# A change to a kernel

A Trainium2 kernel in raw Bass. Each change is traced through the code before it is run; then its result is given, and at the end why.

## The inputs

From the reference program:

~~~python
D_MODEL = 2048
BATCH = 1
SEQ = 256
DEPTH = 1
CHUNK = 64
EPS = 1e-6
ATTN_HEADS = 16
ATTN_KV_HEADS = 2
ATTN_HEAD_DIM = 64
ATTN_GROUP = ATTN_HEADS // ATTN_KV_HEADS
ATTN_WIDTH = ATTN_HEADS * ATTN_HEAD_DIM
ATTN_KV_WIDTH = ATTN_KV_HEADS * ATTN_HEAD_DIM
WINDOW = 128
WINDOW_CHUNKS = WINDOW // CHUNK
HG_WIDTH = D_MODEL - ATTN_WIDTH
HG_EXPAND = 128
HG_HEADS = HG_WIDTH // HG_EXPAND
HG_KEY_DIM = HG_EXPAND
HG_VAL_DIM = HG_WIDTH // HG_HEADS
HG_KEY_WIDTH = HG_HEADS * HG_KEY_DIM
D_MIX = ATTN_WIDTH + HG_WIDTH
D_FF = 5632
CONV_WIDTH = 3
SPLIT_SIZES = (ATTN_WIDTH, ATTN_KV_WIDTH, ATTN_KV_WIDTH, HG_KEY_WIDTH, HG_KEY_WIDTH, HG_WIDTH, HG_WIDTH)
SPLIT_POINTS = tuple(int(s) for s in np.cumsum(SPLIT_SIZES)[:-1])
D_IN_PROJ = int(sum(SPLIT_SIZES))
kernel_name = "hybrid_swa_hgrn2_convffn"
_drawn_inputs = setup_inputs
def setup_inputs(seed: int = 0) -> dict:
    key = jax.random.key(seed)
    ks = jax.random.split(key, 16)
    nrm = jax.random.normal
    return {
        "x": nrm(ks[0], (BATCH, SEQ, D_MODEL), jnp.float32),
        "attn_norm": 1.0 + 0.02 * nrm(ks[1], (DEPTH, D_MODEL), jnp.float32),
        "w_in": nrm(ks[2], (DEPTH, D_MODEL, D_IN_PROJ), jnp.float32) * D_MODEL ** -0.5,
        "q_norm": 1.0 + 0.02 * nrm(ks[3], (DEPTH, ATTN_HEAD_DIM), jnp.float32),
        "k_norm": 1.0 + 0.02 * nrm(ks[4], (DEPTH, ATTN_HEAD_DIM), jnp.float32),
        "attn_sinks": 0.5 * nrm(ks[5], (DEPTH, ATTN_HEADS), jnp.float32),
        "hg_lb_logits": 0.5 * nrm(ks[6], (DEPTH + 1, HG_KEY_WIDTH), jnp.float32),
        "hg_norm": 1.0 + 0.02 * nrm(ks[7], (DEPTH, HG_VAL_DIM), jnp.float32),
        "w_out": nrm(ks[8], (DEPTH, D_MIX, D_MODEL), jnp.float32) * D_MIX ** -0.5,
        "ffn_norm": 1.0 + 0.02 * nrm(ks[9], (DEPTH, D_MODEL), jnp.float32),
        "w_ffn_up": nrm(ks[10], (DEPTH, D_MODEL, 2 * D_FF), jnp.float32) * D_MODEL ** -0.5,
        "ffn_conv_w": nrm(ks[11], (DEPTH, CONV_WIDTH, 2 * D_FF), jnp.float32) * CONV_WIDTH ** -0.5,
        "ffn_conv_b": 0.01 * nrm(ks[12], (DEPTH, 2 * D_FF), jnp.float32),
        "w_ffn_down": nrm(ks[13], (DEPTH, D_FF, D_MODEL), jnp.float32) * D_FF ** -0.5,
    }
def setup_inputs(seed=0):
    import zlib
    import numpy as np
    out = dict(_drawn_inputs(seed))
    spreads = {}
    factors = {'attn_norm': 3.967,
     'q_norm': 8.0,
     'k_norm': 8.0,
     'attn_sinks': 8.0,
     'hg_norm': 6.236,
     'ffn_norm': 11.593,
     'ffn_conv_b': 24.499}
    for name, (base, spread) in spreads.items():
        noise = np.random.default_rng([zlib.crc32(name.encode()), seed]).standard_normal(out[name].shape)
        drawn = base * np.exp(spread * noise) if base else spread * noise
        out[name] = __import__('jax').numpy.asarray(drawn.astype(out[name].dtype))
    for name, factor in factors.items():
        out[name] = (out[name] * factor).astype(out[name].dtype)
    return out
~~~

## The kernel

This version passes the check below. Parts that the changes do not touch are left out, as marked.

~~~python
import concourse.bass as bass
from concourse import mybir
from contextlib import ExitStack
F32 = mybir.dt.float32
F32R = mybir.dt.float32r
I32 = mybir.dt.int32
ACT = mybir.ActivationFunctionType
ALU = mybir.AluOpType
AX = mybir.AxisListType.X
P = 128
D_MODEL, SEQ, CHUNK = 2048, 256, 64
EPS = 1e-6
# ... lines 13 to 18 left out
RING = 4
# ... lines 20 to 23 left out
GT = 512
Q_GROUPS = HEADS * HEAD_DIM // GC
# ... lines 26 to 38 left out
OUT_GROUPS = D_MODEL // GT
COLUMN_TILES = [slice(0, HALF), slice(HALF, P)]
NARROW_TILES = [slice(k, k + NARROW) for k in range(0, P, NARROW)]
CHUNKS = KT // 4
Q_F0 = 1 + Q_GROUPS
QUADS_OUT = KT // 8
Q_OUT = Q_F0 + 4 * PAIRS
Q_UP = Q_OUT + QUADS_OUT * OUT_GROUPS
# ... lines 47 to 59 stand in the diff
K_PAIR_AT = [[SEVEN_ORDER[SEVEN_AT[pair].index(at)] if at in SEVEN_AT[pair] else SEVENS + EIGHT_AT[pair].index(at)
              for at in range(QUADRUPLES)] for pair in range(COLUMN_PAIRS)]
ADDED_BEHIND = (23, "a")
MERGE_BEHIND = [(22, "a"), (43, "b")]
OLD_RING = 4
SLOTS = 4
SMALL_SLOT = SLOTS - 1
def slots_in_turn():
    slot_of, turn = [None] * OLD_RING, 0
    for kind in KINDS[OLD_RING:]:
        if kind in "CD":
            slot_of.append(SMALL_SLOT)
        else:
            slot_of.append(turn % SMALL_SLOT)
            turn += 1
# ... lines 75 to 81 stand in the diff
G_DOWN = G_UP + 2 * UP_GROUPS
KEYS = 2 * P
PENALTIES = 12
FAR = -1e34
ROW = P * 4
EXP_MAX = 2.0 ** 62
FORGET_MIN = 2.0 ** -63
def hybrid_layer(nc, x, attn_norm, w_in, q_norm, k_norm, sinks, lb_logits, hg_norm, w_out,
                 ffn_norm, w_up, conv_w, conv_b, w_down, out):
    ctx = ExitStack()
    with ctx:
        def sb(name, shape, dt=F32):
            return ctx.enter_context(nc.sbuf_tensor(name, shape, dt))
        def sem(name):
            return ctx.enter_context(nc.semaphore(name))
# ... lines 97 to 128 left out
        partial_of_p7 = nc.alloc_sbuf_tensor_at("partial_of_p7", [P, GT], F32, offset=consts_start)[:, :]
        assert consts_start + GT * 4 <= nc.sbuf_base
# ... lines 131 to 165 left out
        C = sb_at(place, "C", [P, 2, 2, SEQ])
# ... lines 167 to 216 left out
        sums_in_dram = nc.dram_tensor("s_parked", (P, PARKED_SUMS * 2 * 3 * P), F32)
        sums_in_dram_v = sums_in_dram.ap().rearrange("p (s n m) -> p s n m", n=2, m=3 * P)
        x2 = sb_at(list(small), "x2", [P, TT, 2 * GT])
        def sb_blocks(name, first, n, dt=F32):
            return sb_at([hs_region[0] + first * GT * 4, nc.sbuf_base], name, [P, n, GT], dt)
        def raw_and_lo(name, first, n):
            return sb_blocks(name, first, n), sb_blocks(name + "_lo", first, n, F32R)
        slots = [raw_and_lo("slot0", 0, 7), raw_and_lo("slot1", 7, 7), raw_and_lo("slot2", 32, 7)]
# ... lines 225 to 232 stand in the diff
        loaded = [sem(f"loaded{i}") for i in range(RING)]
        units_hi = sem("units_hi")
        units_split = sem("units_split")
        units_used = sem("units_used")
        groups_evacuated = sem("groups_evacuated")
        x_loaded = [sem(f"x_loaded{t}") for t in range(TT)]
# ... lines 239 to 279 left out
        o_made, o_squared, o_ln, o_rs = sem("o_made"), sem("o_squared"), sem("o_ln"), sem("o_rs")
        o_gated, o_turned, hg_hi, hg_lo = sem("o_gated"), sem("o_turned"), sem("hg_hi"), sem("hg_lo")
        u_cleared, tap2, tap1, tap0 = sem("u_cleared"), sem("tap2"), sem("tap1"), sem("tap0")
        silu_a, ab_made, gated_hi, gated_lo = (
            sem("silu_a"), sem("ab_made"), sem("gated_hi"), sem("gated_lo"))
        summed_step, s_made, s_rounded, s_split = (
            sem("summed_step"), sem("s_made"), sem("s_rounded"), sem("s_split"))
# ... lines 287 to 292 stand in the diff
        partial_copied, partial_step, q5_added, merged = (
            sem("partial_copied"), sem("partial_step"), sem("q5_added"), sem("merged"))
        banks_merged = sem("banks_merged")
        bank_done, out_added = sem("bank_done"), sem("out_added")
        stored = sem("stored")
        w_in_v = w_in.rearrange("(k p) n -> p k n", p=P)
        w_ig_v = w_in[:, COL_HI:COL_HG + HG_HEADS * HG_DIM].rearrange("(k p) (a n) -> p k a n", p=P, a=2)
# ... lines 300 to 312 left out
        banks_att = [high_banks if quad % 2 else low_banks for quad in range(Q_F0 + 1)]
# ... lines 314 to 322 left out
        IG_QUADS = [Q_F0 + 4 * j + c for j in range(PAIRS) for c in (2, 3)]
        OF_I, OF_G = slice(0, GC), slice(GC, 2 * GC)
        CROSS, WITHIN = slice(P, 2 * P), 2 * P
        def loads_until(quad):
            if isinstance(quad, int):
                return quad + 1 + sum(q <= quad for q in IG_QUADS)
            return quad + 1 + len(IG_QUADS)
        def level_columns(l):
            return l // 4, (l % 4) * P
        def q_of(pair, at):
            return pair * QUADRUPLES + at
        def is_seven(pair, at):
# ... lines 335 to 340 stand in the diff
            return Q_DOWN * RING + sum(len(pieces_of(n)) for n in range(q)) + "abc".index(piece)
        def last_piece_in(q, piece, same_place, blocks):
            last = []
            for n in range(*blocks(q, piece).indices(7)):
                users = [piece_number(m, p) for m in range(OLD_RING, q) if same_place(m) for p in pieces_of(m)
                         if n in range(*blocks(m, p).indices(7))]
# ... lines 347 to 349 left out
        def raw_piece_before(q, piece):
            return last_piece_in(q, piece, lambda m: SLOT_OF[m] == SLOT_OF[q], raw_blocks_of)
        def hi_piece_before(q, piece):
            return last_piece_in(q, piece, lambda m: m % HI_SLOTS == q % HI_SLOTS, blocks_of)
        LAST_OLD = piece_number(OLD_RING - 1, "b")
        def blocks_of(q, piece):
            if is_seven(*divmod(q, QUADRUPLES)):
                return {"a": slice(0, 2), "b": slice(2, 5), "c": slice(5, 7)}[piece]
            if KINDS[q] in "Dd":
                return {"a": slice(3, 5), "b": slice(5, 7)}[piece]
            return {"a": slice(0, 2), "b": slice(5, 7)}[piece]
        def raw_blocks_of(q, piece):
            if SLOT_OF[q] == SMALL_SLOT:
                return {"a": slice(0, 2), "b": slice(2, 4)}[piece]
            return blocks_of(q, piece)
        def slot_of(q, piece, as_lo):
            if SLOT_OF[q] == SMALL_SLOT:
                return slot3["ab".index(piece)][as_lo][:, :, :]
            return slots[SLOT_OF[q]][as_lo][:, blocks_of(q, piece), :]
        def raw_of(q, piece):
            return slot_of(q, piece, 0)
        def lo_slot(q, piece):
            return slot_of(q, piece, 1)
        def hi_slot(q, piece):
            return hi_slots[q % HI_SLOTS][:, blocks_of(q, piece), :]
        def in_large_slot(q):
            return KINDS[q] in "cd"
        def loaded_of(q, piece):
            return (four_loaded if in_large_slot(q) else down_loaded)[piece][SLOT_OF[q]]
        def down_loads(q):
            n = sum(is_seven(*divmod(m, QUADRUPLES)) + 1 for m in range(OLD_RING, q + 1)
                    if SLOT_OF[m] == SLOT_OF[q] and in_large_slot(m) == in_large_slot(q))
# ... lines 382 to 384 left out
        def wait_until_used(engine, number):
            engine.wait_ge(units_used, number + 1 + RING)
# ... lines 387 to 395 left out
        def bank_p7(pair):
            return sums_of[1 - pair][3]
        def out_columns(pair, b):
            return slice((2 * pair + b) * GT, (2 * pair + b + 1) * GT)
        def out_both(pair):
            return slice(2 * pair * GT, 2 * (pair + 1) * GT)
# ... lines 402 to 408 stand in the diff
        AS_MERGED = [(1, 0), (0, 0), (0, 1), (1, 1)]
        LAST_BANKS = [(b, t) for b in range(2) for t in range(TT)]
        def halves(ap, width):
            v = ap.rearrange("p (n two w) -> p n two w", two=2, w=width)
            return v[:, :, 0, :], v[:, :, 1, :]
        block = ctx.enter_context(nc.Block())
        @block.sync
        def _(sp):
            def load_unit(quad, i, view, row, rows_n, col, cols_n):
                sp.wait_ge(units_split, quad * RING + i + 1)
                sp.dma_start(raw[:, i, :].rearrange("p (k n) -> p k n", k=rows_n),
# ... lines 420 to 423 left out
            for t in range(TT):
                sp.dma_start(xt[:, t, :], x_v[:, t, :]).then_inc(x_loaded[t], 16)
            for half, loads in enumerate((half_loaded, loaded[0])):
                sp.dma_start(raw[:, 0, half * HALF_UNIT:(half + 1) * HALF_UNIT].rearrange("p (k n) -> p k n", k=2),
# ... lines 428 to 430 left out
            sp.dma_start(rows[LB:LB + 2 * HG_HEADS, 0, :], lb_logits.rearrange("l (h c) -> (l h) c", c=P))\
                .then_inc(small_loaded, 16)
            for i in range(2):
                c = slice(i * HEAD_DIM, (i + 1) * HEAD_DIM)
                sp.dma_start(rows[Q_GAIN:Q_GAIN + 1, 0, c], q_norm).then_inc(small_loaded, 16)
                sp.dma_start(rows[K_GAIN:K_GAIN + 1, 0, c], k_norm).then_inc(small_loaded, 16)
            sp.dma_start(rows[HG_GAIN:HG_GAIN + 1, 0, :], hg_norm).then_inc(small_loaded, 16)
            sp.dma_start(rows[0:N_CONV, 1, :], conv_b.rearrange("a (r c) -> (a r) c", c=P))\
                .then_inc(conv_loaded, 16)
            for tap in range(CONV):
                sp.dma_start(rows[0:N_CONV, 2 + tap, :],
                             conv_w[tap:tap + 1, :].rearrange("a (r c) -> (a r) c", c=P))\
                    .then_inc(conv_loaded, 16)
            sp.dma_start(sink[:, :], sinks.broadcast_to([P, HEADS])).then_inc(conv_loaded, 16)
            with sp.Fori(0, Q_GROUPS) as g:
                load_channels(g + 1, w_in_v, g * GC + COL_Q)
            def load_i_and_g(quad, j):
                for u in range(2 * RING):
                    q, i = quad + u // RING, u % RING
                    sp.wait_ge(units_split, q * RING + i + 1)
                    for k in range(2):
                        sp.dma_start(raw[:, i, k * GT:(k + 1) * GT].rearrange("p (a n) -> p a n", a=2),
                                     w_ig_v[:, 2 * u + k, :, bass.ds(j * GC, GC)]).then_inc(loaded[i], 16)
            load_channels(Q_F0, w_in_v, COL_HF)
            load_channels(Q_F0 + 1, w_in_v, COL_HQ)
            with sp.Fori(0, PAIRS - 1) as j:
                load_i_and_g(j * 4 + Q_F0 + 2, j)
                load_channels(j * 4 + Q_F0 + 4, w_in_v, j * GC + COL_HF + GC)
                load_channels(j * 4 + Q_F0 + 5, w_in_v, j * GC + COL_HQ + GC)
            load_i_and_g(Q_OUT - 2, PAIRS - 1)
            with sp.Fori(0, OUT_GROUPS) as n:
                for c in range(QUADS_OUT):
                    for i in range(RING):
                        load_unit(n * QUADS_OUT + Q_OUT + c, i, w_out_v, 8 * c + 2 * i, 2, n * GT, GT)
            with sp.Fori(0, UP_GROUPS) as g:
                load_channels(g * 2 + Q_UP, w_up_v, g * GC)
                load_channels(g * 2 + Q_UP + 1, w_up_v, g * GC + D_FF)
            def fetch_sums(pair):
                if pair == 0:
                    sp.wait_ge(gated_lo, UP_GROUPS)
                    sp.wait_ge(sum_parked, 16 * PARKED_SUMS)
                else:
                    sp.wait_ge(stored, 16)
                sp.dma_start(parked_sums[:, :, :, :, :].rearrange("p s n c m -> p (s n c m)").bitcast(F32),
                             sums_in_dram.ap()).then_inc(sums_back, 16)
            def fetch_x2(pair, part):
                if part == 0 and pair == 0:
                    sp.wait_ge(x2_parked, 16 * OUT_GROUPS)
                t, b = X2_PARTS[part]
                if part == X2_PARTS_APART:
                    wait_until_used(sp, piece_number(q_of(pair, SEVEN_AT[pair][LAST_PARKED_TURN]), "c"))
                sp.dma_start(x2[:, t, b * GT:(b + 1) * GT], parked_v[:, t, out_columns(pair, b)]).then_inc(x2_back, 16)
            def load_old(q):
                for r, piece in enumerate("ab"):
                    unit = piece_number(q, piece)
                    sp.wait_ge(units_split, unit + 1)
                    sp.dma_start(raw[:, unit % RING, :], w_down_v[:, 2 * K_PAIR_AT[0][q] + r, out_both(0)])\
                        .then_inc(loaded[unit % RING], 16)
            def wait_for_slot(q, piece):
                before = raw_piece_before(q, piece)
# ... lines 491 to 497 stand in the diff
                q, n = q_of(pair, at), K_PAIR_AT[pair][at]
                a_loaded, b_loaded = loaded_of(q, "a"), loaded_of(q, "b")
                wait_for_slot(q, "a")
                sp.dma_start(raw_of(q, "a")[:, 0, :], w_down_v[:, 2 * n, out_columns(pair, 1)]).then_inc(a_loaded, 16)
                sp.dma_start(raw_of(q, "a")[:, 1, :], u_sums_v[n, 1, :, pair, :]).then_inc(a_loaded, 16)
                wait_for_slot(q, "b")
# ... lines 504 to 509 stand in the diff
                    wait_for_slot(q, piece)
                    sp.dma_start(raw_of(q, piece).rearrange("p b m -> p (b m)"),
                                 w_down_v[:, 2 * K_PAIR_AT[pair][at] + r, out_both(pair)])\
                        .then_inc(loaded_of(q, piece), 16)
# ... lines 514 to 520 stand in the diff
                        continue
                    if is_seven(pair, at):
                        load_seven(pair, at)
                    else:
                        load_four(pair, at)
                    if at == SUMS_BACK_AT[pair]:
                        fetch_sums(pair)
                    for part in range(len(X2_PARTS)):
                        if at == X2_BACK_AT[pair][part]:
                            fetch_x2(pair, part)
        @block.gpsimd
        def _(pool):
            pool.sem_inc(units_split, RING)
            pool.sem_inc(units_used, RING)
# ... lines 535 to 567 left out
                                   ALU.mult).then_inc(penalties_made, 1)
            pool.wait_ge(dist_made, 4)
            for n in range(PENALTIES):
                make_penalty(n)
            pool.wait_ge(x_squared, 2 * TT)
            pool.memset(XK[:, :, :], 0.0).then_inc(xk_cleared, 1)
            for n in range(PENALTIES, HEADS):
# ... lines 575 to 593 stand in the diff
                .then_inc(gains_loaded, 16)
            act.dma_start(rows[KT:2 * KT, 0, :], ffn_norm.rearrange("a (r c) -> (a r) c", c=P))\
                .then_inc(second_gains_loaded, 16)
            act.preload_act_table_set("natural_log_exp_and_others")
            def make_hi(quad, i):
                act.wait_ge(loaded[i], loads_until(quad) * 16)
                act.wait_ge(units_used, quad * RING + i + 1)
                act.copy(w_hi[:, i, :], raw[:, i, :]).then_inc(units_hi, 1)
# ... lines 602 to 620 left out
            def first_hi(n):
                act.wait_ge(x_transposed, n + 1)
                high_parts_of_x(n, slice(P if n == 0 else 0, SEQ)).then_inc(h_hi, 1)
            def first_squares(t, half):
                c = slice(half * (D_MODEL // 2), (half + 1) * (D_MODEL // 2))
# ... lines 626 to 629 left out
            high_parts_of_x(0, slice(0, P)).then_inc(front_hi, 1)
            first_hi(0)
            act.wait_ge(loaded[0], loads_until(0) * 16)
            act.copy(w_hi[:, 0, HALF_UNIT:], raw[:, 0, HALF_UNIT:]).then_inc(units_hi, 1)
# ... lines 634 to 680 left out
            def copy_halves(quad, n, banks):
                act.wait_ge(units_used, (quad + 2) * RING)
                if n == 0:
                    act.wait_ge(k_normed, 1)
                elif n <= Q_GROUPS:
# ... lines 686 to 747 left out
            def q_slot(j, quad, attention_ends=False):
                sigmoid_exp(Q_F0 + 2 * j + 1, SG[:, :])
# ... lines 750 to 774 left out
            def i_slot(j, quad):
                sigmoid_exp(Q_F0 + 2 * j + 2, QE[:, :, :].rearrange("p a t -> p (a t)"))
# ... lines 777 to 791 left out
            def f_slot_of_next(j, quad, last=False):
                act.wait_ge(units_used, (quad + 1) * RING)
# ... lines 794 to 819 left out
            q_slot(0, Q_F0 + 1, attention_ends=True)
            for j in range(PAIRS - 1):
                i_slot(j, j * 4 + Q_F0 + 2)
                g_slot(j, j * 4 + Q_F0 + 3)
                f_slot_of_next(j, j * 4 + Q_F0 + 4)
                q_slot(j + 1, j * 4 + Q_F0 + 5)
# ... lines 826 to 829 left out
            def second_norm(n):
                act.wait_ge(groups_evacuated, G_OUT + n + 1 + BANK_PAIRS)
                c = slice(n * GT, (n + 1) * GT)
# ... lines 833 to 882 left out
            def hi_of_sums(g):
                blocks = C[:, 1, :, :].rearrange("p c (t m) -> p (c t) m", t=TT)
# ... lines 885 to 889 left out
                act.copy(gated[:, 2 * g, P:2 * P], blocks[:, 0, :])
                act.copy(s_tiles[g][0][:, :, :], blocks[:, 1:4, :]).then_inc(s_rounded, 1)
# ... lines 892 to 895 left out
            for g in range(SEVENS + 1):
# ... lines 897 to 900 left out
                if g < SEVENS:
                    hi_of_sums(g)
            with act.Fori(SEVENS + 1, UP_GROUPS - 1) as g:
# ... lines 904 to 908 left out
            def hi_of(pair, at):
                q = q_of(pair, at)
                for piece in pieces_of(q):
                    if piece == "c":
                        act.wait_ge(t4_made, seven_of(pair, at) + 1)
                    else:
                        wait_for_down(act, q, piece)
                    if q == OLD_RING:
                        act.wait_ge(units_split, {"a": LAST_OLD - 3, "b": LAST_OLD - 1, "c": LAST_OLD}[piece] + 1 + RING)
                    elif q == OLD_RING + 1:
                        act.wait_ge(units_split, LAST_OLD + 1 + RING)
                        wait_until_used(act, {"a": LAST_OLD - 3, "b": LAST_OLD - 2, "c": LAST_OLD - 1}[piece])
                    else:
                        wait_until_used(act, hi_piece_before(q, piece))
                    act.copy(hi_slot(q, piece), raw_of(q, piece)).then_inc(units_hi, 1)
                    if (q, piece) in MERGE_BEHIND:
                        copy_partial(MERGE_BEHIND.index((q, piece)))
            def copy_partial(pair):
                wait_until_used(act, piece_number(q_of(pair, SEVEN_AT[pair][-1]), "c"))
# ... lines 928 to 935 left out
            for n, (b, t) in enumerate(LAST_BANKS[:-1]):
                act.wait_ge(out_added, 4 + n + 1)
                act.dma_start(out_v[:, t, out_columns(1, b)], x2[:, t, b * GT:(b + 1) * GT]).then_inc(stored, 16)
            for n, half in enumerate((FIRST_HALF, SECOND_HALF)):
                c = out_columns(1, 1)
                act.wait_ge(out_added, 8 + n)
                act.dma_start(out_v[:, 1, c.start + half.start:c.start + half.stop],
                              x2[:, 1, GT + half.start:GT + half.stop]).then_inc(stored, 16)
            act.wait_ge(stored, 16 * (1 + len(LAST_BANKS) + 1))
        @block.vector
        def _(dve):
            def make_lo(quad, i):
                dve.wait_ge(units_hi, quad * RING + i + 1)
                dve.tensor_tensor(w_lo[:, i, :], raw[:, i, :], w_hi[:, i, :].bitcast(F32), ALU.subtract)\
                    .then_inc(units_split, 1)
            def evacuate(group, n, units, dst):
                dve.wait_ge(units_used, units + RING)
# ... lines 953 to 978 left out
            def first_lo(n):
                dve.wait_ge(h_hi, n + 1)
                low_parts_of_x(n, slice(P if n == 0 else 0, SEQ)).then_inc(h_lo, 1)
            def take(quad, src, dst):
                dve.wait_ge(units_used, (quad + 2) * RING)
# ... lines 984 to 1010 left out
            low_parts_of_x(0, slice(0, P)).then_inc(front_lo, 1)
# ... lines 1012 to 1014 left out
            dve.tensor_tensor(w_lo[:, 0, 0:HALF_UNIT], raw[:, 0, 0:HALF_UNIT], w_hi[:, 0, 0:HALF_UNIT].bitcast(F32),
                              ALU.subtract).then_inc(half_split, 1)
            first_lo(0)
            dve.wait_ge(units_hi, 1)
            dve.tensor_tensor(w_lo[:, 0, HALF_UNIT:], raw[:, 0, HALF_UNIT:], w_hi[:, 0, HALF_UNIT:].bitcast(F32),
                              ALU.subtract).then_inc(units_split, 1)
# ... lines 1021 to 1030 left out
            dve.tensor_scalar(later, far[first], float(CHUNK), None, ALU.add).then_inc(dist_made, 1)
# ... lines 1032 to 1043 left out
            dve.tensor_reduce(ss[:, :], ss_part[:, :, 0:2], AX, ALU.add).then_inc(q_eps_from, 1)
            dve.wait_ge(q_eps_from, 1)
            dve.tensor_scalar(q_eps[:, :], ss[:, :], EPS / D_MODEL, EPS * EPS, ALU.mult, ALU.add).then_inc(x_summed, 1)
# ... lines 1047 to 1054 left out
            dve.tensor_tensor(lb_t[:, 2, :], l1, lb_t[:, 0, :], ALU.subtract).then_inc(param_step, 1)
            make_lo(1, 2)
            dve.wait_ge(param_exp, 1)
            dve.tensor_tensor(lb_t[:, 3, :], lb_t[:, 1, :], lb_t[:, 2, :], ALU.add).then_inc(param_step, 1)
# ... lines 1059 to 1063 left out
            dve.tensor_scalar(one_lb[:, :], lb[:, :], -1.0, 1.0, ALU.mult, ALU.add).then_inc(params_made, 1)
# ... lines 1065 to 1082 left out
            def bias_and_max(g, pair):
# ... lines 1084 to 1086 left out
                for half in range(2):
# ... lines 1088 to 1091 left out
                    for t in range(TT):
                        k = slice(t * P, (t + 1) * P)
                        last = dve.scalar_tensor_tensor(PR[:, h, k],
                                                        bank_s[half][:, pair * KEYS + t * P:pair * KEYS + (t + 1) * P],
                                                        q_scale[:, pair, t, half:half + 1],
                                                        penalty[:, n % PENALTIES, k], ALU.mult, ALU.add)
# ... lines 1098 to 1108 left out
            def scale_p(g, pair):
# ... lines 1110 to 1112 left out
                dve.tensor_tensor(d, d, exp_sink[:, g % 2, :, 2 * pair:2 * pair + 2], ALU.add)\
# ... lines 1114 to 1121 left out
            def att_mix_lo(g):
                dve.wait_ge(att_hi, g + 1)
                dve.tensor_tensor(mix[:, 2 * g:2 * g + 2, SEQ:2 * SEQ],
                                  banks_o_att[g][:, :].rearrange("p (a t) -> p a t", a=2),
                                  mix[:, 2 * g:2 * g + 2, 0:SEQ].bitcast(F32), ALU.subtract)\
# ... lines 1127 to 1144 left out
            def hg_mix_lo(j):
                dve.wait_ge(hg_hi, j + 1)
                rows_of = slice(2 * j + KT // 2, 2 * j + 2 + KT // 2)
                dve.scalar_tensor_tensor(mix[:, rows_of, SEQ:2 * SEQ],
                                         bank_o[:, :].rearrange("p (a t) -> p a t", a=2),
                                         cols[:, HG_GAIN:HG_GAIN + 1], mix[:, rows_of, 0:SEQ].bitcast(F32),
                                         ALU.mult, ALU.subtract).then_inc(hg_lo, 1)
# ... lines 1152 to 1154 left out
            def left_exponents(l):
# ... lines 1156 to 1158 left out
                return dve.tensor_tensor(E[:, l, 0, :].rearrange("p (n w) -> p n w", w=w), r, b_left,
                                         ALU.subtract)
            def right_exponents(l):
# ... lines 1162 to 1164 left out
                return dve.tensor_tensor(E[:, l, 1, :].rearrange("p (n w) -> p n w", w=w), b_right, r,
                                         ALU.subtract)
# ... lines 1167 to 1177 left out
            def q_slot(j, quad, attention_ends=False):
# ... lines 1179 to 1184 left out
                dve.tensor_scalar(K[:, :, :].rearrange("p a t -> p (a t)"), fe, -1.0, 1.0,
                                  ALU.mult, ALU.add).then_inc(k_made, 1)
# ... lines 1187 to 1193 left out
                dve.tensor_tensor_scan(B[:, :], tile_start[:, :], LF[:, :], 0.0, ALU.mult, ALU.add)\
# ... lines 1195 to 1207 left out
                dve.tensor_tensor(centre, in_blocks[:, :, 1:2], in_blocks[:, :, 2:3], ALU.add)\
# ... lines 1209 to 1214 left out
                dve.scalar_tensor_tensor(QB[:, :].rearrange("p (n w) -> p n w", w=BLOCK), in_blocks, 2.0,
                                         centre.broadcast_to([P, 2 * SEQ // BLOCK, BLOCK]),
                                         ALU.mult, ALU.subtract).then_inc(exponents_made, 1)
# ... lines 1218 to 1294 left out
            q_slot(0, Q_F0 + 1, attention_ends=True)
            for j in range(PAIRS - 1):
                i_slot(j, j * 4 + Q_F0 + 2)
                g_slot(j, j * 4 + Q_F0 + 3)
                f_slot_of_next(j, j * 4 + Q_F0 + 4)
                q_slot(j + 1, j * 4 + Q_F0 + 5)
# ... lines 1301 to 1304 left out
            def add_to_x(group, units, n):
                dve.wait_ge(units_used, units + RING)
                c = bass.ds(n * GT, GT)
                for t in range(TT):
                    last = dve.tensor_tensor(xt[:, t, c], xt[:, t, c], pair_of(group)[t][:, :], ALU.add)
# ... lines 1310 to 1328 left out
            dve.tensor_reduce(ss[:, :], ss_part[:, :, :], AX, ALU.add).then_inc(x_summed, 1)
# ... lines 1330 to 1332 left out
            def taps(n, ab, g, quad):
# ... lines 1334 to 1336 left out
                for tap, before, after in ((1, tap2, tap1), (0, tap1, tap0)):
                    for c in range(2):
                        col = g * 2 + ab * (N_CONV // 2) + c + conv_col(tap)
                        dve.wait_ge(before, n * 2 + c + 1)
                        dve.scalar_tensor_tensor(C[:, ab, c, :], U[:, c, tap:tap + SEQ],
                                                 cols[:, bass.ds(col, 1)], C[:, ab, c, :],
                                                 ALU.mult, ALU.add).then_inc(after, 1)
# ... lines 1344 to 1348 left out
            def b_work(g, quad, sums_too=False):
# ... lines 1350 to 1357 left out
                dve.tensor_tensor(gated[:, bass.ds(g * 2, 2), SEQ:2 * SEQ], C[:, 1, :, :],
                                  gated[:, bass.ds(g * 2, 2), 0:SEQ].bitcast(F32), ALU.subtract)\
# ... lines 1360 to 1363 left out
            def sums_of_activations(g):
                blocks = C[:, 1, :, :].rearrange("p c (t m) -> p (c t) m", t=TT)
                a11, a21, a12, a22 = [blocks[:, n, :] for n in range(4)]
                dve.wait_ge(gated_lo, g + 1)
                dve.tensor_tensor(a22, a21, a22, ALU.subtract).then_inc(summed_step, 1)
                dve.wait_ge(summed_step, 3 * g + 1)
                dve.tensor_tensor(a21, a11, a21, ALU.subtract).then_inc(summed_step, 1)
                dve.wait_ge(summed_step, 3 * g + 2)
                dve.tensor_tensor(a11, a22, a11, ALU.subtract).then_inc(summed_step, 1)
                dve.wait_ge(summed_step, 3 * g + 3)
                dve.tensor_tensor(a12, a11, a12, ALU.add).then_inc(s_made, 1)
            def lo_of_sums(g):
                blocks = C[:, 1, :, :].rearrange("p c (t m) -> p (c t) m", t=TT)
                dve.wait_ge(s_rounded, g + 1)
                dve.tensor_tensor(gated[:, 2 * g, SEQ + P:2 * SEQ], blocks[:, 0, :],
                                  gated[:, 2 * g, P:2 * P].bitcast(F32), ALU.subtract)
                dve.tensor_tensor(s_tiles[g][1][:, :, :], blocks[:, 1:4, :],
                                  s_tiles[g][0][:, :, :].bitcast(F32), ALU.subtract).then_inc(s_split, 1)
            for g in range(SEVENS):
# ... lines 1383 to 1385 left out
            with dve.Fori(SEVENS, UP_GROUPS - 1) as g:
# ... lines 1387 to 1390 left out
            c0, c1 = slice(0, GT), slice(GT, 2 * GT)
            def free_the_banks(pair):
                wait_until_used(dve, piece_number(q_of(pair, SEVEN_AT[pair][-1]), "c"))
                dve.wait_ge(x2_back, 16 * 4 * (pair + 1))
                dve.tensor_tensor(x2[:, 0, c0], x2[:, 0, c0], bank_q5(pair)[:, :], ALU.add)
                dve.tensor_tensor(x2[:, 1, c0], x2[:, 1, c0], bank_q5(pair)[:, :], ALU.add).then_inc(banks_merged, 1)
                dve.wait_ge(partial_copied, pair + 1)
                dve.tensor_tensor(x2[:, 0, c1], x2[:, 0, c1], bank_p1(pair)[:, :], ALU.add).then_inc(banks_merged, 1)
                dve.tensor_tensor(partial, partial, bank_p6(pair)[:, :], ALU.add).then_inc(banks_merged, 1)
                dve.wait_ge(banks_merged, 4 * pair + 3)
                dve.tensor_tensor(partial_of_p7, partial, bank_p7(pair)[:, :], ALU.add).then_inc(banks_merged, 1)
            def rest_of_merge(pair):
                dve.wait_ge(banks_merged, 4 * pair + 4)
                dve.tensor_tensor(x2[:, 0, c0], x2[:, 0, c0], partial, ALU.subtract)
                dve.tensor_tensor(x2[:, 1, c1], x2[:, 1, c1], partial_of_p7, ALU.add)
                dve.tensor_tensor(x2[:, 1, c0], x2[:, 1, c0], partial_of_p7, ALU.subtract).then_inc(merged, 1)
            def split(q, piece):
                dve.wait_ge(units_hi, piece_number(q, piece) + 1)
                dve.tensor_tensor(lo_slot(q, piece), raw_of(q, piece), hi_slot(q, piece).bitcast(F32),
                                  ALU.subtract).then_inc(units_split, 1)
            def sums_of_weights(pair, at):
                q, s = q_of(pair, at), seven_of(pair, at)
# ... lines 1413 to 1432 stand in the diff
                    if (q, piece) in MERGE_BEHIND:
                        free_the_banks(MERGE_BEHIND.index((q, piece)))
            def add_last(pair):
                dve.wait_ge(merged, pair + 1)
                for n, (b, t) in enumerate(LAST_BANKS):
                    c = slice(b * GT, (b + 1) * GT)
                    if n < len(LAST_BANKS) - 1 or pair == 1:
                        dve.wait_ge(bank_done, pair * (len(LAST_BANKS) - 1) + n + 1)
                    else:
                        wait_until_used(dve, piece_number(q_of(pair, QUADRUPLES - 1), "b"))
                    dve.tensor_tensor(x2[:, t, c], x2[:, t, c], bank_c(pair, t, b)[:, :], ALU.add)\
                        .then_inc(out_added, 1)
            for pair in range(COLUMN_PAIRS):
                for at in range(QUADRUPLES):
                    if q_of(pair, at) >= OLD_RING:
# ... lines 1448 to 1452 left out
            wait_until_used(dve, piece_number(q_of(1, QUADRUPLES - 1), "b"))
            dve.wait_ge(out_added, 8)
            second = slice(GT + GT // 2, 2 * GT)
            dve.tensor_tensor(x2[:, 1, second], x2[:, 1, second], last_half(1), ALU.add).then_inc(out_added, 1)
        @block.tensor
        def _(pe):
            def transpose(dst, src, n=P):
                return pe.transpose(dst, src, ident[0:n, 0:n])
            def keep_busy(times, c=slice(0, P)):
                for _ in range(times):
                    pe.matmul(bank[7][:, c], all_mean[:, :], all_mean[:, :], start=True, stop=True)
            def turn_x(n, t):
# ... lines 1465 to 1469 left out
                elif n == 0:
# ... lines 1471 to 1480 left out
            def high(i, banks, first, final):
                for k in range(4):
                    for b in range(2):
                        c = slice(k * GC + b * P, k * GC + (b + 1) * P)
# ... lines 1485 to 1487 left out
            def low(i, banks):
                for k in range(4):
                    for b in range(2):
                        c = slice(k * GC + b * P, k * GC + (b + 1) * P)
# ... lines 1492 to 1494 left out
            def unit_channels(quad, i, banks, in_the_middle=None):
                pe.wait_ge(units_split, quad * RING + i + 1 + RING)
# ... lines 1497 to 1499 left out
                else:
                    low(i, banks)
                    if in_the_middle is not None:
                        in_the_middle()
                    last = high(i, banks, False, i == RING - 1)
                last.then_inc(units_used, 1)
            def quad_channels(quad, banks):
                for i in (0, 1):
                    pe.wait_ge(units_split, quad * RING + i + 1 + RING)
                    high(i, banks, i == 0, False)
                for i in (0, 1):
                    low(i, banks).then_inc(units_used, 1)
                for i in (2, 3):
                    pe.wait_ge(units_split, quad * RING + i + 1 + RING)
                    low(i, banks)
                for i in (2, 3):
                    high(i, banks, False, i == RING - 1).then_inc(units_used, 1)
            def unit_tokens(quad, i, group, src, k0, k_all):
                pe.wait_ge(units_split, quad * RING + i + 1 + RING)
                banks = pair_of(group)
                for t in range(TT):
                    for k in range(2):
                        hi, lo = w_hi[:, i, k * GT:(k + 1) * GT], w_lo[:, i, k * GT:(k + 1) * GT]
# ... lines 1523 to 1527 left out
                last.then_inc(units_used, 1)
# ... lines 1529 to 1537 left out
            keep_busy(3, slice(P, 2 * P))
# ... lines 1539 to 1542 left out
            HIGH, LOW = slice(0, SEQ), slice(SEQ, 2 * SEQ)
            def first_products(i, tiles, weights, x_part, last_of_all=False):
                for k in tiles:
                    tile = RING * i + k
                    for b in range(2):
                        at = k * GC + b * P
                        last = pe.matmul(bank[0][:, b * SEQ:(b + 1) * SEQ], weights[:, i, at:at + P],
                                         hs[:, tile, x_part],
                                         start=(tile == 0 and b == 0 and weights is w_hi and x_part is HIGH),
                                         stop=(last_of_all and tile == KT - 1), skip_group_check=True)
                return last
            def first_of_all():
# ... lines 1555 to 1561 left out
                pe.wait_ge(units_hi, 1)
                pe.wait_ge(h_hi, 2)
                first_products(0, (2, 3), w_hi, HIGH)
                pe.wait_ge(units_split, 1 + RING)
                first_products(0, (2, 3), w_lo, HIGH)
                pe.wait_ge(h_lo, 2)
                first_products(0, (2, 3), w_hi, LOW).then_inc(units_used, 1)
            def first_unit(i):
                pe.wait_ge(units_hi, i + 1)
# ... lines 1571 to 1576 left out
                pe.wait_ge(units_split, i + 1 + RING)
                first_products(i, (0, 1, 2, 3), w_lo, HIGH)
                pe.wait_ge(h_lo, 2 * i + 2)
                first_products(i, (2, 3), w_hi, LOW, True).then_inc(units_used, 1)
# ... lines 1581 to 1613 left out
            def scores(g):
# ... lines 1615 to 1619 left out
                rows_of = [slice(half * HEAD_DIM, (half + 1) * HEAD_DIM) for half in range(2)]
                for pair in range(2):
                    for t in range(TT):
                        at = pair * KEYS + t * P
                        for half in range(2):
                            r = rows_of[half]
                            for c in range(2):
                                queries = slice(t * P + c * CHUNK, t * P + (c + 1) * CHUNK)
# ... lines 1628 to 1653 left out
            def times_v(g):
# ... lines 1655 to 1658 left out
                c = slice(kv * HEAD_DIM, (kv + 1) * HEAD_DIM)
# ... lines 1660 to 1663 left out
                for part in range(2):
                    q = slice(part * CHUNK, (part + 1) * CHUNK)
# ... lines 1666 to 1689 left out
            def unit_i_and_g(quad, i, j, u):
                pe.wait_ge(units_split, quad * RING + i + 1 + RING)
                for t in range(TT):
                    for k in range(2):
                        hi, lo = w_hi[:, i, k * GT:(k + 1) * GT], w_lo[:, i, k * GT:(k + 1) * GT]
# ... lines 1695 to 1700 left out
                last.then_inc(units_used, 1)
# ... lines 1702 to 1707 left out
            def i_slot(j, quad):
                pe.wait_ge(w_in_taken, Q_F0 + 2 * j + 1)
                for i in range(RING):
                    unit_i_and_g(quad, i, j, i)
            def head_scores():
                for h in range(2):
                    tile = slice(h * P, (h + 1) * P)
# ... lines 1715 to 1724 left out
                for l in reversed(range(NL - 1)):
                    b, at_l = level_columns(l)
                    for h in range(2):
                        for t in range(TT):
                            token, right = h * SEQ + t * P, (h * TT + t) * HALF
                            at = at_l + t * HALF
                            for s in COLUMN_TILES if 2 * LEVELS[l] > NARROW else NARROW_TILES:
                                q = slice(s.start // 2, s.stop // 2)
# ... lines 1733 to 1770 left out
            def f_slot_of_next(j, quad):
                pe.wait_ge(w_in_taken, Q_F0 + 2 * j + 2)
# ... lines 1773 to 1776 left out
            pe.wait_ge(w_in_taken, Q_F0)
# ... lines 1778 to 1833 left out
            def four(pair, at):
                q = q_of(pair, at)
                for r, piece in enumerate("ab"):
                    pe.wait_ge(units_split, piece_number(q, piece) + 1 + RING)
# ... lines 1838 to 1845 left out
                    last.then_inc(units_used, 1)
            def last_by_banks(pair):
                at = QUADRUPLES - 1
                q = q_of(pair, at)
                def add(n, r, c=slice(0, GT), dst=None, start=False):
                    b, t = LAST_BANKS[n]
                    piece = "ab"[r]
                    pe.wait_ge(units_split, piece_number(q, piece) + 1 + RING)
# ... lines 1854 to 1857 left out
                for n in range(len(LAST_BANKS) - 1):
                    add(n, 0)
                    add(n, 1).then_inc(bank_done, 1)
                add(3, 0, FIRST_HALF)
                add(3, 1, FIRST_HALF).then_inc(bank_done, 1)
                pe.wait_ge(banks_merged, 4 * (pair + 1))
                add(3, 0, SECOND_HALF, last_half(pair), True)
                add(3, 1, SECOND_HALF, last_half(pair)).then_inc(units_used, 2)
            def seven(pair, at):
# ... lines 1867 to 1876 left out
                pe.wait_ge(units_split, piece_number(q, "a") + 1 + RING)
                three(bank_p1(pair), *of_gated(2 * n, 0), *hi_and_lo(q, "a", 0), first, final)
                three(bank_p7(pair), *sum_3, *hi_and_lo(q, "a", 1), first, final).then_inc(units_used, 1)
                pe.wait_ge(units_split, piece_number(q, "b") + 1 + RING)
                three(bank_c(pair, 0, 0), *minus_sum_4, *hi_and_lo(q, "b", 0), False, False)
                three(bank_c(pair, 0, 1), *of_gated(2 * n + 1, 0), *hi_and_lo(q, "b", 1), False, False)
                three(bank_q5(pair), *sum_1, *hi_and_lo(q, "b", 2), first, final).then_inc(units_used, 1)
                pe.wait_ge(units_split, piece_number(q, "c") + 1 + RING)
                three(bank_p6(pair), *sum_2, *hi_and_lo(q, "c", 0), first, final)
                three(bank_c(pair, 1, 1), *of_gated(2 * n + 1, 1), *hi_and_lo(q, "c", 1), False, False)\
                    .then_inc(units_used, 1)
            for pair in range(COLUMN_PAIRS):
                for at in range(QUADRUPLES):
                    if pair == 0 and at == SEVEN_AT[0][0]:
                        pe.wait_ge(groups_evacuated, G_DOWN + BANK_PAIRS)
                        pe.wait_ge(s_split, SEVENS)
# ... lines 1893 to 1923 left out
~~~

## The check

Each version is built for the chip and then run in the instruction-level simulator with its race detector on. The run must end, and the outputs must be finite and agree with the reference within bounds. A version can fail by a data race, a semaphore race, a deadlock, NaN or inf, wrong values, a read of memory that it has not written, or a refusal by the build. The simulator fills memory that was never written with NaN and refuses most reads of bytes that still belong to an earlier tile. The race detector takes semaphore waits and drains, with what follows from them, as order. Queue order serves between TensorE's matmuls and transposes, except in the row-tile case below; on another engine it does not order a compute instruction's write after an earlier compute instruction's read, whatever the distance. It also counts as data races, when nothing orders them, two engines on one PSUM bank and 32-partition quadrant, reads included; two matmuls from different row tiles of one tiling mode into one bank and quadrant; and two Pool instructions in which different Q7 cores both read or both write the same 16 partitions, the cores being counted from each operand's start partition. A wait on an engine's compute instruction covers its earlier compute instructions. Most reads of SBUF or PSUM bytes last written under another tensor's name are refused, padding included.

## Change 1, to the kernel above

~~~diff
--- before.py
+++ after.py
@@ -47,13 +47,14 @@
 Q_DOWN = Q_UP + 2 * UP_GROUPS
 QUADRUPLES = KT_FF // 2
 COLUMN_PAIRS = OUT_GROUPS // 2
-PATTERNS = ["CCCCSSSSSDSSSSSDSSSSSc", "CcSSDSSSSSDSSSSSDSSSCc"]
+PATTERNS = ["CCCCSSSSSSSSDSSSSSSSSc", "CcSSSDSSSSSSSDSSSSSSCc"]
 KINDS = "".join(PATTERNS)
 SEVENS = PATTERNS[0].count("S")
 SEVEN_AT = [[at for at, kind in enumerate(pattern) if kind == "S"] for pattern in PATTERNS]
 EIGHT_AT = [[at for at, kind in enumerate(pattern) if kind != "S"] for pattern in PATTERNS]
 RESIDENT_SUMS = 14
 PARKED_SUMS = SEVENS - RESIDENT_SUMS
+SECOND_SUM_IN_DRAM = (2, 4, 6, 8, 10, 12)
 LAST_PARKED_TURN = 6
 FIRST_PARKED_TURN = LAST_PARKED_TURN - PARKED_SUMS + 1
 SEVEN_ORDER = [*range(FIRST_PARKED_TURN), *range(RESIDENT_SUMS, SEVENS), *range(FIRST_PARKED_TURN, RESIDENT_SUMS)]
@@ -75,7 +76,8 @@
     return slot_of
 SLOT_OF = slots_in_turn()
 HI_SLOTS = 2
-SUM_STEP = (13, 3)
+FIRST_SUM_QUAD = Q_F0
+SUM_STEP = (4, 1)
 SCRATCH = 1024
 G_OUT = 0
 G_UP = G_OUT + OUT_GROUPS
@@ -225,8 +227,8 @@
         slot3 = [raw_and_lo("slot3a", 14, 2), raw_and_lo("slot3b", 30, 2)]
         hi_slots = [sb_blocks("hi_slot0", 16, 7, F32R), sb_blocks("hi_slot1", 23, 7, F32R)]
         partial = sb_blocks("partial", 39, 1)[:, 0, :]
-        u_sums = nc.dram_tensor("u_sums", (SEVENS * 2 * P, 2 * GT), F32)
-        u_sums_v = u_sums.ap().rearrange("(n j p) (c m) -> n j p c m", j=2, p=P, m=GT)
+        u_sums = nc.dram_tensor("u_sums", (SEVENS * 3 * P, 2 * GT), F32)
+        u_sums_v = u_sums.ap().rearrange("(n j p) (c m) -> n j p c m", j=3, p=P, m=GT)
         parked = nc.dram_tensor("x2_parked", (SEQ, D_MODEL), F32)
         parked_v = parked.ap().rearrange("(t p) n -> p t n", p=P)
         bank = [ctx.enter_context(nc.psum_tensor(f"bank{i}", [P, 512], F32)) for i in range(8)]
@@ -287,6 +289,7 @@
         sum_parked, sums_back = sem("sum_parked"), sem("sums_back")
         x2_parked, x2_back = sem("x2_parked"), sem("x2_back")
         down_loaded = {piece: [sem(f"down_loaded_{piece}{n}") for n in range(SLOTS)] for piece in "ab"}
+        second_sum_loaded = [sem(f"second_sum_loaded{n}") for n in range(SMALL_SLOT)]
         four_loaded = {piece: [sem(f"four_loaded_{piece}{n}") for n in range(SMALL_SLOT)] for piece in "ab"}
         t2_made, t4_made = sem("t2_made"), sem("t4_made")
         sums_copied, sums_added = sem("sums_copied"), sem("sums_added")
@@ -335,6 +338,14 @@
             return PATTERNS[pair][at] == "S"
         def seven_of(pair, at):
             return pair * SEVENS + SEVEN_AT[pair].index(at)
+        def second_sum_in_dram(q):
+            pair, at = divmod(q, QUADRUPLES)
+            return is_seven(pair, at) and K_PAIR_AT[pair][at] in SECOND_SUM_IN_DRAM
+        def second_sums_loaded(q):
+            n = sum(second_sum_in_dram(m) and SLOT_OF[m] == SLOT_OF[q] for m in range(OLD_RING, q + 1))
+            return 16 * n
+        def second_sums_made(q):
+            return sum(is_seven(*divmod(m, QUADRUPLES)) and not second_sum_in_dram(m) for m in range(q + 1))
         def pieces_of(q):
             return "abc" if is_seven(*divmod(q, QUADRUPLES)) else "ab"
         def piece_number(q, piece):
@@ -402,7 +413,7 @@
         X2_PARTS = [(1, 1), (1, 0), (0, 0), (0, 1)]
         X2_PARTS_APART = 2 - (PARKED_SUMS - 1)
         SUMS_BACK_AT = [5, 7]
-        X2_BACK_AT = [[5, 5, 17, 17], [13, 13, 19, 19]]
+        X2_BACK_AT = [[5, 17, 17, 17], [13, 19, 19, 19]]
         FIRST_HALF, SECOND_HALF = slice(0, GT // 2), slice(GT // 2, GT)
         def last_half(pair):
             return bank_q5(pair)[:, FIRST_HALF]
@@ -491,7 +502,7 @@
                 if before is not None:
                     wait_until_used(sp, before)
                 elif SLOT_OF[q] == 2:
-                    wait_until_used(sp, LAST_OLD - 3 if piece == "a" else LAST_OLD - 1)
+                    wait_until_used(sp, LAST_OLD - {"a": 3, "b": 1, "c": 0}[piece])
                 elif SLOT_OF[q] == SMALL_SLOT and piece == "b":
                     wait_until_used(sp, LAST_OLD)
             def load_seven(pair, at):
@@ -504,6 +515,10 @@
                 sp.dma_start(raw_of(q, "b")[:, 0:2, :].rearrange("p b m -> p (b m)"),
                              w_down_v[:, 2 * n + 1, out_both(pair)]).then_inc(b_loaded, 16)
                 sp.dma_start(raw_of(q, "b")[:, 2, :], u_sums_v[n, 0, :, pair, :]).then_inc(b_loaded, 16)
+                if second_sum_in_dram(q):
+                    wait_for_slot(q, "c")
+                    sp.dma_start(raw_of(q, "c")[:, 0, :], u_sums_v[n, 2, :, pair, :])\
+                        .then_inc(second_sum_loaded[SLOT_OF[q]], 16)
             def load_four(pair, at):
                 q = q_of(pair, at)
                 for r, piece in enumerate("ab"):
@@ -514,7 +529,7 @@
             for q in range(OLD_RING):
                 load_old(q)
             wait_until_used(sp, Q_DOWN * RING - 1)
-            sp.wait_ge(sums_added, 16 * 2 * SEVENS)
+            sp.wait_ge(sums_added, 16 * (2 * SEVENS + len(SECOND_SUM_IN_DRAM)))
             for pair in range(COLUMN_PAIRS):
                 for at in range(QUADRUPLES):
                     if q_of(pair, at) < OLD_RING:
@@ -575,19 +590,31 @@
                 pool.wait_ge(biased, n - PENALTIES + 1)
                 make_penalty(n)
             def wait_for_step(step):
-                pool.wait_ge(units_used, (Q_F0 + 3) * RING + step * SUM_STEP[0] // SUM_STEP[1] + RING)
+                pool.wait_ge(units_used, FIRST_SUM_QUAD * RING + step * SUM_STEP[0] // SUM_STEP[1] + RING)
             def column_block(tile, c):
                 return w_down_v[:, tile, :].rearrange("p (pair c m) -> p pair c m", c=2, m=GT)[:, :, c, :]
+            step, copied, added = 0, 0, 0
             for n in range(SEVENS):
-                wait_for_step(4 * n)
+                wait_for_step(step)
                 pool.dma_start(u_sums_v[n, 0], column_block(2 * n, 1)).then_inc(sums_copied, 16)
-                wait_for_step(4 * n + 1)
+                wait_for_step(step + 1)
                 pool.dma_start(u_sums_v[n, 1], column_block(2 * n + 1, 0)).then_inc(sums_copied, 16)
-                wait_for_step(4 * n + 2)
-                pool.wait_ge(sums_copied, 16 * 2 * (n + 1))
+                step, copied = step + 2, copied + 2
+                if n in SECOND_SUM_IN_DRAM:
+                    wait_for_step(step)
+                    pool.dma_start(u_sums_v[n, 2], column_block(2 * n + 1, 0)).then_inc(sums_copied, 16)
+                    step, copied = step + 1, copied + 1
+                wait_for_step(step)
+                pool.wait_ge(sums_copied, 16 * copied)
                 for j in range(2):
-                    wait_for_step(4 * n + 2 + j)
+                    wait_for_step(step + j)
                     pool.dma_start(u_sums_v[n, j], column_block(2 * n, 0), accum_op=ALU.add).then_inc(sums_added, 16)
+                step, added = step + 2, added + 2
+                if n in SECOND_SUM_IN_DRAM:
+                    wait_for_step(step)
+                    pool.wait_ge(sums_added, 16 * added)
+                    pool.dma_start(u_sums_v[n, 2], u_sums_v[n, 0], accum_op=ALU.add, max_dma_last_dim=2 * GT * 4).then_inc(sums_added, 16)
+                    step, added = step + 1, added + 1
         @block.scalar
         def _(act):
             act.dma_start(rows[0:KT, 0, :], attn_norm.rearrange("a (r c) -> (a r) c", c=P))\
@@ -1413,20 +1440,32 @@
                 b21, b22, t1 = [raw_of(q, "b")[:, m, :] for m in range(3)]
                 t2, t4 = [raw_of(q, "c")[:, m, :] for m in range(2)]
                 wait_for_down(dve, q, "b")
-                before = raw_piece_before(q, "c")
-                if before is not None:
-                    wait_until_used(dve, before)
-                elif SLOT_OF[q] == 2:
-                    wait_until_used(dve, LAST_OLD)
-                dve.tensor_tensor(t2, t1, b21, ALU.add).then_inc(t2_made, 1)
-                dve.wait_ge(t2_made, s + 1)
+                if second_sum_in_dram(q):
+                    dve.wait_ge(second_sum_loaded[SLOT_OF[q]], second_sums_loaded(q))
+                else:
+                    before = raw_piece_before(q, "c")
+                    if before is not None:
+                        wait_until_used(dve, before)
+                    elif SLOT_OF[q] == 2:
+                        wait_until_used(dve, LAST_OLD)
+                    dve.tensor_tensor(t2, t1, b21, ALU.add).then_inc(t2_made, 1)
+                    dve.wait_ge(t2_made, second_sums_made(q))
                 dve.tensor_tensor(t4, t2, b22, ALU.add).then_inc(t4_made, 1)
+            def split_both(q):
+                dve.wait_ge(units_hi, piece_number(q, "c") + 1)
+                blocks = slice(blocks_of(q, "b").start, blocks_of(q, "c").stop)
+                raw_b_and_c, lo_b_and_c = [slots[SLOT_OF[q]][as_lo][:, blocks, :] for as_lo in range(2)]
+                dve.tensor_tensor(lo_b_and_c, raw_b_and_c, hi_slots[q % HI_SLOTS][:, blocks, :].bitcast(F32),
+                                  ALU.subtract).then_inc(units_split, 2)
             def lo_of(pair, at):
                 q = q_of(pair, at)
+                if is_seven(pair, at):
+                    sums_of_weights(pair, at)
+                    split(q, "a")
+                    dve.wait_ge(t4_made, seven_of(pair, at) + 1)
+                    split_both(q)
+                    return
                 for piece in pieces_of(q):
-                    if piece == "b" and is_seven(pair, at):
-                        sums_of_weights(pair, at)
-                        dve.wait_ge(t4_made, seven_of(pair, at) + 1)
                     split(q, piece)
                     if (q, piece) == ADDED_BEHIND:
                         add_last(0)
~~~

### Trace

1. The diff, hunk by hunk.
 - PATTERNS go to 16 `S` each. SEVENS becomes 16, PARKED_SUMS 2, and `SECOND_SUM_IN_DRAM` has six entries.
 - FIRST_SUM_QUAD = Q_F0 and SUM_STEP = (4, 1).
 - DRAM tensor `u_sums` gets three planes per n.
 - New semaphores `second_sum_loaded[3]`.
 - Helpers `second_sum_in_dram`, `second_sums_loaded` and `second_sums_made`.
 - X2_BACK_AT entries move.
 - `wait_for_slot` covers piece c.
 - `load_seven` may DMA block 0 of piece c.
 - The sync gate on `sums_added` rises.
 - Pool's DMA loop gets plane 2 and a running `step`.
 - Vector: t2 becomes conditional, `split_both` is new, and sums come before the split of a.

2. Patterns. Pair 0 is 4+8+1+8+1 = 22 and pair 1 is 2+3+1+7+1+6+2 = 22, both with 16 `S`. FIRST_PARKED_TURN = 5, so SEVEN_ORDER = 0..4, 14, 15, 5..13, which is 16 entries. The eights number six in each pair, so K pairs 16..21 are covered. ADDED_BEHIND (23,"a") is pair 1 at 1, `c`. MERGE_BEHIND q22 is `C` and q43 is `c`. None of them is a seven, so the early `return` in `lo_of` skips none of these hooks.

3. Slots. q4..q11 take 0,1,2,0,1,2,0,1; q12 takes 3; q13..q20 take 2,0,1,2,0,1,2,0. K in DRAM falls on q6(slot 2), q8(1), q13(2), q15(1), q17(0), q19(2). Can two second-sum loads share a semaphore in flight? Each is preceded by `wait_for_slot(q, "c")`, which waits for the former user of blocks 5:7 in that slot, and that use followed its own load. The counts 16·n per slot hold. For q6 `before` is None, so the wait is `LAST_OLD - 0`, the same as the wait Vector used to make.

4. Raw and lo share bytes (`raw_and_lo` places both at `first`), so the split is in place. Is any raw read after its lo is written? t2 and t4 read raw b before `split_both`. ScalarE's copies of b and c are covered by `units_hi` at piece c + 1. Vector's own reads are covered by `dve.wait_ge(t4_made, ...)`. ScalarE reads block 5, written by DMA, only after `t4_made`, which follows Vector's wait on `second_sum_loaded`. `t2_made` counts only the non-DRAM sevens, as `second_sums_made` does. One increment of 2 on `units_split` satisfies TensorE's b and c waits. These orders close.

5. x2 and parked sums. Two parked sums take 2·3072 = 6144 bytes per partition, three of x2's four 2048-byte blocks if they start where x2 does (that placement is left out). X2_PARTS_APART = 1 makes every part except (1,1) wait for turn 6. Part 1 precedes parts 2 and 3 at trips 17 and 19. Pair 1's part 0 at trip 13 follows the `stored` wait at trip 7. It is consistent.

6. Pool's DMA order. For n = 2, three copies run, then `sums_copied` is waited at 16·copied, then two accumulates. `sums_added` is then waited at 16·added before plane 2 accumulates plane 0. The full count is waited, and the Trainium skill's DMA page gives that as the order between dependent DMAs; accumulate from GpSimd is also where that page puts it. Whether the builder takes `max_dma_last_dim` in this form cannot be seen here. Total increments: 2·16 + 6 = 38, matching `2 * SEVENS + len(SECOND_SUM_IN_DRAM)`.

7. Can each `wait_for_step` be met? The threshold is FIRST_SUM_QUAD·RING + 4·step + RING. Units cover four k tiles with `k*GC + b*P` for b in 0,1, so GC = 256 and Q_GROUPS = 1024/256 = 4; Q_F0 = 5. The threshold is therefore 24 + 4·step.
 The steps per n are 4, or 6 where n is in SECOND_SUM_IN_DRAM. Starts: n=0 at 0, n=1 at 4, n=2 at 8, n=3 at 14. All six extras precede n=14, so n=14 starts at 14·4 + 12 = 68 and n=15 at 72. The last wait is step 75, 24 + 300 = 324.

8. What can `units_used` reach? It starts at 4 by `pool.sem_inc(units_used, RING)`. Eight heads in twos give PAIRS = 4, so Q_OUT = 5+16 = 21. Q_UP = 21 + 2·4 = 29. UP_GROUPS = 5632/256 = 22 gives Q_DOWN = 73. Units before the down phase are 292, so the value is 296. `load_old` supplies q0..q3, two pieces each, eight more units: 304.
 As a cross-check, the old constants gave a last threshold of 32 + 59·13//3 + 4 = 32 + 255 + 4 = 291, just under 296, which agrees with this count.

9. Does anything past 304 become possible while Pool waits? Sync runs `load_old`, then `wait_until_used(sp, Q_DOWN * RING - 1)`, then `sp.wait_ge(sums_added, 16 * (2 * SEVENS + len(SECOND_SUM_IN_DRAM)))` = 608, before any load of q4. TensorE's q4 pieces need `units_split`, which needs ScalarE's and Vector's work on the loaded q4. So 304 is the ceiling until all 38 accumulates are finished.

10. Running the end by hand.
 - n=13 starts at 64, last step 67, threshold 292: met.
 - n=14: step 68 wants 296, 69 wants 300, 70 wants 304. All are reachable if the old quads are consumed. Step 71, the accumulate for j=1, wants 24 + 284 = 308.
 - With a ceiling of 304 it never passes. Pool stops there, and n=15 (312 to 324) is never reached.
 - `sums_added` stops at 16·(2·14 + 6 + 1) = 560, below 608.

 Sync waits on Pool, Pool waits on TensorE's use counter, and TensorE waits for pieces that Sync has not loaded. The cycle is closed and does not depend on schedule.

11. Could the omitted lines raise `units_used` further? Every printed wait, such as `number + 1 + RING` with piece_number starting at `Q_DOWN * RING`, assumes exactly one count per unit. Extra increments would contradict those waits.

12. Weighing. Slot reuse, in-place splitting and the second sums close with their waits. The pacing of Pool's steps does not: 76 steps at 4 units each overrun the units available before the gate by 20. No earlier certain fault was found, so the forecast is a hang, with Pool waiting for 308 while the counter stands at 304.

Verdict before the run: it deadlocks (chance of passing: 4 in 100).

### Result

The version deadlocked.

~~~text
DeadlockException: Deadlock detected!
simulate(): machine quiescent with 43 timeline(s) still parked — deadlock:
  core 0 I-1104: parked on SemWait { wait: SyncWait { sync_type: semaphore, id: 106, ant_name: Some("units_used"), wait_mode: sem_ge_imm, wait_value: Some(308), wait_reg: None }, receive_overhead_ns: 8 }
  core 0 I-2804: parked on SemWait { wait: SyncWait { sync_type: semaphore, id: 217, ant_name: Some("down_loaded_a0"), wait_mode: sem_ge_imm, wait_value: Some(32), wait_reg: None }, receive_overhead_ns: 4 }
  core 0 I-5318: parked on SemWait { wait: SyncWait { sync_type: semaphore, id: 221, ant_name: Some("down_loaded_b0"), wait_mode: sem_ge_imm, wait_value: Some(32), wait_reg: None }, receive_overhead_ns: 7 }
  core 0 I-611: parked on SemWait { wait: SyncWait { sync_type: semaphore, id: 237, ant_name: Some("sums_added"), wait_mode: sem_ge_imm, wait_value: Some(608), wait_reg: None }, receive_overhead_ns: 0 }
  core 0 I-8632: parked on SemWait { wait: SyncWait { sync_type: semaphore, id: 105, ant_name: Some("units_split"), wait_mode: sem_ge_imm, wait_value: Some(305), wait_reg: None }, receive_overhead_ns: 29 }
[cut]
~~~

## Trying a fix

Steps 7 to 10 found this. I-1104 is Pool's `units_used` wait for 308, and I-611 Sync's `sums_added` wait for 608. The last of the 76 steps must ask for no more than the 296 available before the down phase; a smaller `SUM_STEP` supplies that and keeps all sums.

~~~diff
--- before.py
+++ after.py
@@ -78,5 +78,5 @@
 HI_SLOTS = 2
 FIRST_SUM_QUAD = Q_F0
-SUM_STEP = (4, 1)
+SUM_STEP = (18, 5)
 SCRATCH = 1024
 G_OUT = 0
~~~

The last threshold becomes 20 + 75·18//5 + 4 = 294, below 296, so Pool can issue all 38 accumulates and Sync's gate at 608 opens without the old quads. Plane 2's order rests on semaphore counts and stays. The risk lies behind the gate, which the run never passed: the in-place `split_both`, the new loads of piece c, and two parked sums beside x2, whose placement is left out. Their printed waits close, so a pass is likely. Chance of passing: 84 in 100.

The patched version passed the check.

The run confirms that the cycle is gone and that the printed lines behind the gate pass together; none was tested alone, and the patched version was not run on a chip. The patch cures the fault; it gives up the spacing of four units a step, for 3.6. "must ask for no more than the 296" is too strict: up to 304 can be met. "opens without the old quads" holds for the count only: Sync reaches the gate after `load_old`.

## Why change 1 failed

The deciding rule comes from the code: a wait must be reachable by increments that do not depend on it. Before the change the last wait, 291, lay below the count reached before the gate, so Pool never depended on what Sync held back. A chip would hang too; the Trainium skill's page on debugging hangs lists an unsatisfiable set of semaphore waits as a cause.

The trace in hindsight. The forecast was right. Step 10 decided it, with steps 8 and 9 for the ceiling. Recounted, 76 steps, 292 units, 560, 608 and the overrun of 20 all hold, and so does the old kernel's last threshold of 291. Steps 7 and 8 infer GC, Q_GROUPS and PAIRS from printed uses, since their definitions or inputs are left out; the parked values agree with the inferences. Step 5 leaves the placement of x2 and the parked sums open, and step 6 leaves `max_dma_last_dim` open. The build accepted that argument, since the simulator ran, and the patched version, which keeps both places, passed.

To carry over. When a change adds steps to a loop paced by another engine's progress counter, or moves its start or spacing, compute the last threshold and compare it with the largest count reachable before any gate that waits on that loop.
